# A change to a kernel

A Trainium2 kernel in Tile for eight cores. Each change is traced through the code before it is run; then its result is given, and at the end why.

## The inputs

From the reference program:

~~~python
D_MODEL = 1024
BATCH = 1
SEQ = 512
DEPTH = 2
CHUNK = 64
HEAD_DIM = 64
ROPE_THETA = 10000.0
EPS = 1e-6
NEG = -1e30
SWA_WINDOW = 128
SWA_CHUNKS = SWA_WINDOW // CHUNK
SWA_Q_HEADS = 8
SWA_KV_HEADS = 2
SWA_GROUP = SWA_Q_HEADS // SWA_KV_HEADS
SWA_WIDTH = SWA_Q_HEADS * HEAD_DIM
SWA_KV_WIDTH = SWA_KV_HEADS * HEAD_DIM
SSM_WIDTH = 256
SSM_GROUP_CH = 16
SSM_GROUPS = SSM_WIDTH // SSM_GROUP_CH
SSM_STATE = 64
SSM_DT_MIN = 1e-3
SSM_DT_MAX = 1e-1
FOX_HEADS = 4
FOX_WIDTH = FOX_HEADS * HEAD_DIM
FOX_BLOCK = 128
MIX_WIDTH = SWA_WIDTH + SSM_WIDTH + FOX_WIDTH
D_FF = 2816
IN_SIZES = (SWA_WIDTH, SWA_KV_WIDTH, SWA_KV_WIDTH, SSM_WIDTH, FOX_WIDTH, FOX_WIDTH, FOX_WIDTH, FOX_HEADS)
IN_WIDTH = sum(IN_SIZES)
IN_SPLITS = tuple(int(s) for s in np.cumsum(IN_SIZES)[:-1])
MIX_SPLITS = (SWA_WIDTH, SWA_WIDTH + SSM_WIDTH)
kernel_name = "hymba_swa_s5_fox_macaron_trunk"
~~~

The reference program's inputs, by name, type and shape, before any split over the cores:

~~~text
x: bfloat16 [1, 512, 1024]
norm_gains: bfloat16 [2, 6, 1024]
ffn1_gate: bfloat16 [2, 1024, 2816]
ffn1_up: bfloat16 [2, 1024, 2816]
ffn1_down: bfloat16 [2, 2816, 1024]
w_in: bfloat16 [2, 1024, 1796]
swa_sinks: bfloat16 [2, 8]
ssm_lambda_re: bfloat16 [2, 16, 64]
ssm_lambda_im: bfloat16 [2, 16, 64]
ssm_log_dt: bfloat16 [2, 16]
ssm_b_re: bfloat16 [2, 16, 64, 16]
ssm_b_im: bfloat16 [2, 16, 64, 16]
ssm_c_re: bfloat16 [2, 16, 16, 64]
ssm_c_im: bfloat16 [2, 16, 16, 64]
ssm_d: bfloat16 [2, 256]
ssm_glu_w: bfloat16 [2, 256, 256]
ssm_glu_b: bfloat16 [2, 256]
fox_f_bias: bfloat16 [2, 4]
mix_norm_gain: bfloat16 [2, 1024]
w_out: bfloat16 [2, 1024, 1024]
ffn2_gate: bfloat16 [2, 1024, 2816]
ffn2_up: bfloat16 [2, 1024, 2816]
ffn2_down: bfloat16 [2, 2816, 1024]
~~~

## The kernel

This version passes the check below. Parts that the changes do not touch are left out, as marked.

~~~python
import contextlib
import heapq
import math
import ml_dtypes
import numpy as np
from concourse import mybir
import concourse.bass as bass
BF = mybir.dt.bfloat16
F32 = mybir.dt.float32
AF = mybir.ActivationFunctionType
ALU = mybir.AluOpType
AX = mybir.AxisListType
W8 = ("core_a", "core_b", "hbm")
G8 = [list(range(8))]
EPS = 1e-6
NEG = -1e30
MAGIC = 12582912.0
DEPTH = 2
FT = (128, 128, 96)
class Tasks:
    HOP = 0.12
    def __init__(self, banks):
        self.free = {}
        self.now = 0.0
        self.heap = []
        self.n = 0
        self.banks = banks
        self.bank_queue = []
    def spawn(self, gen, t=None):
        ev = Event()
        self._push(self.now if t is None else t, gen, ev)
        return ev
    def _push(self, t, gen, ev):
        self.n += 1
        heapq.heappush(self.heap, (t, self.n, gen, ev))
    def run(self):
        while self.heap:
# ... lines 38 to 49 left out
            elif y == "bank":
                if self.banks:
                    self.banks -= 1
                    self._push(t, gen, ev)
                else:
                    self.bank_queue.append((t, gen, ev))
            elif y == "free":
                if self.bank_queue:
                    t2, g2, e2 = self.bank_queue.pop(0)
                    self._push(max(t, t2), g2, e2)
                else:
                    self.banks += 1
                self._push(t, gen, ev)
            else:
                for eng, dur in y:
                    if eng is not None:
# ... lines 66 to 72 left out
    def __init__(self):
        self.time = None
        self.waiters = []
    def fire(self, tasks, t):
        self.time = t
        for t2, gen, ev in self.waiters:
            tasks._push(max(t, t2), gen, ev)
def input_shard_spec():
    spec = {
        "swa_sinks": (None, W8),
        "ssm_lambda_re": (None, W8, None),
        "ssm_lambda_im": (None, W8, None),
        "ssm_log_dt": (None, W8),
        "ssm_b_re": (None, W8, None, None),
# ... lines 87 to 97 left out
def _tables():
# ... lines 99 to 118 left out
    bf = np.concatenate([cos, sin, perm, causal, restack, ind], 1).astype(ml_dtypes.bfloat16)
    ident = np.eye(128, dtype=np.float32).astype(ml_dtypes.bfloat16)
    pair = (np.arange(128)[:, None] % 32 == np.arange(128)[None, :] % 32).astype(np.float32)
    return np.ascontiguousarray(bf), np.ascontiguousarray(ident), np.ascontiguousarray(pair)
def kernel(tc, ins, outs):
    nc = tc.nc
    out = outs[0]
    bf_np, id_np, pair_np = _tables()
    bf_dram = nc.inline_tensor(bf_np, name="tab_bf")
    id_dram = nc.inline_tensor(id_np, name="tab_id")
    pair_dram = nc.inline_tensor(pair_np, name="tab_pair")
    pid = nc.sync.partition_id()
    with contextlib.ExitStack() as es:
        const = es.enter_context(tc.sbuf_pool(name="const", bufs=1))
        wp = es.enter_context(tc.sbuf_pool(name="wp", bufs=1))
        work = es.enter_context(tc.sbuf_pool(name="work", bufs=1))
        ps = es.enter_context(tc.psum_pool(name="ps", bufs=1))
        tasks = Tasks(8)
        def bank(shape, dt=F32, name="bank"):
            return ps.tile(list(shape), dt, tag="bank", bufs=8, name=name)
        def wk(shape, dt, name, s, bufs=1):
            return work.tile(list(shape), dt, tag=f"{name}_{s}", name=name, bufs=bufs)
        def fl(t):
            return t[:].rearrange("p a b -> p (a b)")
        def r8(ap):
            return ap.rearrange("p (r f) -> p r f", r=8)
        x = ins["x"]
        ng = ins["norm_gains"]
        mg = ins["mix_norm_gain"]
        ident_t = const.tile([128, 128], BF, name="ident")
        pair_t = const.tile([128, 128], F32, name="pair")
        grow = const.tile([128, 128], BF, name="grow")
        h = [const.tile([128, 2, 128], F32, name=f"h{s}") for s in range(2)]
        hx = [wk([128, 2, 128], BF, "xn", s) for s in range(2)]
        def load_x(s):
            rows = x[0, bass.ds(pid * 32 + s * 256, 32), :].rearrange("r (g q d) -> q r g d", g=2, q=4)
            for q in range(4):
                nc.sync.dma_start(out=hx[s][q * 32:(q + 1) * 32], in_=rows[q])
        nc.gpsimd.memset(grow[96:128, :], 0.0)
        load_x(0)
        nc.scalar.dma_start(out=pair_t[:], in_=pair_dram[:, :])
        nc.scalar.dma_start(out=ident_t[:], in_=id_dram[:, :])
        nc.scalar.dma_start(out=grow[0:96, :], in_=ng.rearrange("l i (k p) -> (l i k) p", p=128))
        nc.scalar.dma_start(out=grow[96:112, 0:64], in_=mg[:, 0:512].rearrange("l (r p) -> l r p", p=64))
        nc.scalar.dma_start(out=grow[96:104, 64:128], in_=mg[:, 768:1024].rearrange("l (r p) -> l r p", p=64))
        nc.scalar.dma_start(out=grow[112:116, :], in_=mg[:, 512:768].rearrange("l (k p) -> l k p", p=128))
        nc.scalar.dma_start(out=grow[116:120, :], in_=ins["ssm_glu_b"].rearrange("l (k p) -> l k p", p=128))
        load_x(1)
        ident, pair = ident_t[:], pair_t[:]
        ones_b = const.tile([128, 128], BF, name="ones_b")
        nc.vector.memset(ones_b[:], 1.0)
        negrow = const.tile([1, 64], BF, name="negrow")
        nc.vector.memset(negrow[:], NEG)
        ones_f = const.tile([33, 256], F32, name="ones_f")
        nc.vector.memset(ones_f[:], 1.0)
        mhalf = const.tile([128, 4], F32, name="mhalf")
        nc.vector.memset(mhalf[:], -0.5)
        epsv = const.tile([128, 3], F32, name="epsv")
        nc.vector.memset(epsv[:, 0:2], EPS)
        nc.vector.memset(epsv[:, 2:3], 16 * EPS)
        warm = const.tile([1, 4], F32, name="warm")
        nc.scalar.activation(warm[:], mhalf[0:1, :], AF.Exp)
        gT = const.tile([128, 120], F32, name="gT")
        hglub = const.tile([128, 4], F32, name="hglub")
        gmix = const.tile([128, 2, 8], F32, name="gmix")
        def prep_gains():
            yield "bank"
            gt_ps = bank([128, 120], BF, name="gt_ps")
            nc.tensor.transpose(gt_ps[:], grow[0:120, :], ident[0:120, 0:120])
            nc.vector.tensor_copy(gT[:], gt_ps[:])
            yield "free"
            nc.vector.tensor_scalar(hglub[:], gT[:, 116:120], 0.5, None, ALU.mult)
            for l in range(2):
                nc.gpsimd.tensor_copy(gmix[0:64, l, :], gT[0:64, 96 + 8 * l:104 + 8 * l])
                nc.gpsimd.tensor_copy(
                    gmix[64:128, l, :].rearrange("p (d t) -> p d t", t=2),
                    gT[64:128, 96 + 4 * l:100 + 4 * l].unsqueeze(2).to_broadcast([64, 4, 2]),
                )
            yield [("pe", 0.1), ("dve", 0.4)]
        def gpre(l, i):
            return gT[:, (l * 6 + i) * 8:(l * 6 + i) * 8 + 8]
        last_loads = []
        def load(**kw):
            d = nc.sync.dma_start(**kw)
            if len(last_loads) >= 3:
                tc.add_manual_dep(
                    d.ins, last_loads[-3].ins.name,
                    mybir.DependencyInfo(mybir.DependencyClass.Sync, mybir.DependencyReason.DATA),
                    reason="few weight loads in flight",
                )
            last_loads.append(d)
        def load_gpost(l, i):
            gp = wp.tile([128, 2, 128], BF, name=f"gpost{l}{i}")
            def build():
                yield "bank"
                p = bank([128, 2, 128], name="gp_ps")
                base = (l * 6 + i) * 8
                for g in range(2):
                    sel = wk([96, 128], BF, "gsel", "x", 2)
                    nc.vector.tensor_copy(
                        sel[:].rearrange("p (q r) -> p q r", q=4),
                        ident[0:96, base + 4 * g:base + 4 * g + 4].unsqueeze(2).to_broadcast([96, 4, 32]),
                    )
                    nc.tensor.matmul(p[:, g], sel[:], grow[0:96, :], start=True, stop=True)
                yield [("dve", 0.2), ("pe", 0.13)]
                nc.vector.tensor_copy(gp[:], p[:])
                yield "free"
                yield [("dve", 0.3)]
            return gp, build
        def load_ffn(l, f):
            w = {}
            for nm in ("gate", "up"):
                w[nm] = wp.tile([128, 8, 352], BF, name=f"w_{nm}{l}{f}")
            for k2 in range(2):
                for nm in ("gate", "up"):
                    src = ins[f"{f}_{nm}"][l].rearrange("(k p) c -> p k c", p=128)
                    load(out=w[nm][:, 4 * k2:4 * k2 + 4], in_=src[:, 4 * k2:4 * k2 + 4])
            wd = wp.tile([128, 3, 1024], BF, name=f"w_down{l}{f}")
            load(out=wd[:, 0:2], in_=ins[f"{f}_down"][l, 0:256].rearrange("(t p) d -> p t d", p=128))
            load(out=wd[0:96, 2], in_=ins[f"{f}_down"][l, 256:352])
            w["down"] = wd
            return w
        def load_mix(l):
            w = {}
            wi = wp.tile([128, 8, 417], BF, name=f"w_in{l}")
            src = ins["w_in"][l].rearrange("(k p) c -> p k c", p=128)
            segs = [
                (384, 32, pid * 32 + 768),
                (416, 1, pid // 2 + 1792),
                (0, 64, pid * 64),
                (64, 64, (pid // 4) * 64 + 512),
                (128, 64, (pid // 2) * 64 + 1024),
                (192, 64, (pid // 2) * 64 + 1280),
                (320, 64, (pid // 4) * 64 + 640),
                (256, 64, (pid // 2) * 64 + 1536),
            ]
            for do, n, so in segs:
                load(out=wi[:, :, do:do + n], in_=src[:, :, bass.ds(so, n)])
            w["in"] = wi
            glu = wp.tile([128, 2, 256], BF, name=f"glu{l}")
            load(out=glu[:], in_=ins["ssm_glu_w"][l].rearrange("(k p) d -> p k d", p=128))
            wo = wp.tile([128, 8, 1024], BF, name=f"w_out{l}")
            wsrc = ins["w_out"][l, 0:512].rearrange("(r p) d -> p r d", p=64)
            for r2 in range(2):
                load(out=wo[0:64, 4 * r2:4 * r2 + 4], in_=wsrc[:, 4 * r2:4 * r2 + 4])
            load(out=wo[64:128, 0:4], in_=ins["w_out"][l, 768:1024].rearrange("(r p) d -> p r d", p=64))
            wob = wp.tile([128, 2, 1024], BF, name=f"w_outb{l}")
            load(out=wob[:], in_=ins["w_out"][l, 512:768].rearrange("(k p) d -> p k d", p=128))
            w.update(out=wo, outb=wob, glu=glu)
            w["hglub"] = hglub[:, 2 * l:2 * l + 2]
            w["gmix"] = gmix[:, l, :]
            w["gmixb"] = gT[:, 112 + 2 * l:114 + 2 * l]
            return w
        def mix_state():
            w = {n: Event() for n in ("decay", "ssm", "swa", "fox")}
            w["KS"] = work.tile([64, 512], BF, name="KS")
            w["KF"] = work.tile([128, 512], BF, name="KF")
            w["V"] = work.tile([128, 4, 128], BF, name="V")
            w["Vsw"] = work.tile([128, 4, 64], BF, name="Vsw")
            w["csum"] = work.tile([128, 512], F32, tag="csum", name="csum")
            w["gst"] = work.tile([128, 2, 512], BF, tag="gst", name="gst")
            nc.gpsimd.memset(w["KF"][64:128, :], 0.0)
            nc.gpsimd.memset(w["Vsw"][64:128, 0, :], 0.0)
            return w
        raw = const.tile([128, 5, 2], BF, name="ssm_raw")
        bb = const.tile([128, 2, 2, 16], BF, name="ssm_bb")
        cb = const.tile([32, 2, 2, 64], BF, name="ssm_cb")
        draw = const.tile([33, 2, 2], BF, name="draw")
        def load_ssm():
            q = nc.scalar
            for l in range(2):
                q.dma_start(out=raw[:, 0, l:l + 1], in_=ins["ssm_lambda_re"][l].rearrange("g p -> (g p)").unsqueeze(1))
                q.dma_start(out=raw[:, 1, l:l + 1], in_=ins["ssm_lambda_im"][l].rearrange("g p -> (g p)").unsqueeze(1))
            for g in range(2):
                q.dma_start(out=raw[g * 64:(g + 1) * 64, 2], in_=ins["ssm_log_dt"][:, g].unsqueeze(0).to_broadcast([64, 2]))
            q.dma_start(out=raw[:, 3], in_=ins["swa_sinks"][:, 0].unsqueeze(0).to_broadcast([128, 2]))
            for j, nm in enumerate(("ssm_b_re", "ssm_b_im")):
                q.dma_start(out=bb[:, j], in_=ins[nm].rearrange("l g p c -> (g p) l c"))
            for j, nm in enumerate(("ssm_c_re", "ssm_c_im")):
                q.dma_start(out=cb[:, j], in_=ins[nm].rearrange("l g c p -> (g c) l p"))
            q.dma_start(out=draw[0:32, 0], in_=ins["ssm_d"].rearrange("l c -> c l"))
            q.dma_start(out=draw[32:33, 1], in_=ins["fox_f_bias"][:, 0].unsqueeze(0))
        def ssm_tiles(l):
            return dict(
                tabA=const.tile([128, 2, 512], BF, name=f"tabA{l}"),
                tabB=const.tile([128, 2, 512], BF, name=f"tabB{l}"),
                mag=const.tile([128, 1], F32, name=f"mag{l}"),
                bT=const.tile([32, 2, 128], BF, name=f"bT{l}"),
                cT=const.tile([128, 4, 32], BF, name=f"cT{l}"),
                dcol=const.tile([33, 2], F32, name=f"dcol{l}"),
                sink=const.tile([128, 2], F32, name=f"sink{l}"),
            )
        def ssm_prep(l, sp, iota):
            v = nc.vector
            dcol, sink, mag, tabA, tabB = sp["dcol"], sp["sink"], sp["mag"], sp["tabA"], sp["tabB"]
            v.tensor_copy(dcol[0:32, 0:1], draw[0:32, 0, l:l + 1])
            v.tensor_scalar(dcol[32:33, 1:2], draw[32:33, 1, l:l + 1], -1.0, None, ALU.mult)
            sc = work.tile([128, 32], F32, name="ssm_sc")
            def c(i):
                return sc[:, i:i + 1]
            LR, LI, DT, MAG, F, T0, T1, C1, S1, NR, NI, DEN, ZR, ZI = range(14)
            v.tensor_copy(sink[:, 0:1], raw[:, 3, l:l + 1])
            v.tensor_scalar(sink[:, 1:2], raw[:, 3, l:l + 1], 8.0, None, ALU.mult)
            v.tensor_scalar(c(LR), raw[:, 0, l:l + 1], -1e-4, None, ALU.min)
            v.tensor_copy(c(LI), raw[:, 1, l:l + 1])
            nc.scalar.activation(c(DT), raw[:, 2, l:l + 1], AF.Exp)
            yield [("dve", 0.4), ("act", 0.15)]
            nc.scalar.activation(mag[:], c(LR), AF.Exp, scale=c(DT))
            v.tensor_tensor(c(F), c(LI), c(DT), ALU.mult)
            v.tensor_scalar(c(F), c(F), 1.0 / (2 * math.pi), None, ALU.mult)
            yield [("act", 0.15), ("dve", 0.3)]
            v.tensor_scalar(c(T0), c(F), MAGIC, MAGIC, ALU.add, ALU.subtract)
            v.tensor_tensor(c(F), c(F), c(T0), ALU.subtract)
            yield [("dve", 0.3)]
            ang = [work.tile([128, 512], F32, tag=t_, name="ssm_ang") for t_ in ("Pf_x", "gst")]
            rnd = work.tile([128, 512], F32, tag="csum", name="ssm_rnd")
            v.tensor_scalar(ang[0][:], iota[:], c(F), 0.25, ALU.mult, ALU.add)
            yield [("dve", 0.3)]
            v.tensor_scalar(ang[1][:], iota[:], c(F), None, ALU.mult)
            yield [("dve", 0.3)]
            W = 6.283185
            for j in range(2):
                v.tensor_scalar(rnd[:], ang[j][:], MAGIC, MAGIC, ALU.add, ALU.subtract)
                yield [("dve", 0.3)]
                v.tensor_tensor(ang[j][:], ang[j][:], rnd[:], ALU.subtract)
                yield [("dve", 0.6)]
            for j in range(2):
                nc.scalar.activation(tabA[:, j], ang[j][:], AF.Sin, scale=W)
                nc.scalar.activation(c(C1 + j), ang[j][:, 1:2], AF.Sin, scale=W)
            yield [("act", 3.6)]
            v.tensor_scalar(tabB[:, 0], tabA[:, 1], -1.0, None, ALU.mult)
            yield [("dve", 0.2)]
            v.tensor_copy(tabB[:, 1], tabA[:, 0])
            v.tensor_tensor(c(NR), mag[:], c(C1), ALU.mult)
            yield [("dve", 0.3)]
            v.tensor_scalar(c(NR), c(NR), -1.0, None, ALU.add)
            v.tensor_tensor(c(NI), mag[:], c(S1), ALU.mult)
            v.tensor_tensor(c(T0), c(LR), c(LR), ALU.mult)
            v.tensor_tensor(c(T1), c(LI), c(LI), ALU.mult)
            yield [("dve", 0.3)]
            v.tensor_tensor(c(DEN), c(T0), c(T1), ALU.add)
            v.reciprocal(c(DEN), c(DEN))
            v.tensor_tensor(c(T0), c(NR), c(LR), ALU.mult)
            yield [("dve", 0.4)]
            v.scalar_tensor_tensor(c(T0), c(NI), c(LI), c(T0), ALU.mult, ALU.add)
            v.tensor_tensor(c(ZR), c(T0), c(DEN), ALU.mult)
            v.tensor_tensor(c(T0), c(NR), c(LI), ALU.mult)
# ... lines 366 to 370 left out
            bt = work.tile([128, 2, 16], F32, name="ssm_bt")
            bblk = work.tile([128, 2, 32], BF, name="ssm_bblk")
            nc.gpsimd.memset(bblk[:], 0.0)
            v.tensor_scalar(bt[:, 0], bb[:, 1, l], c(ZI), None, ALU.mult)
            v.tensor_scalar(bt[:, 1], bb[:, 0, l], c(ZI), None, ALU.mult)
            yield [("dve", 0.3)]
            for g in range(2):
                p = slice(g * 64, (g + 1) * 64)
                v.scalar_tensor_tensor(bblk[p, 0, g * 16:(g + 1) * 16], bb[p, 0, l], sc[p, ZR:ZR + 1], bt[p, 0], ALU.mult, ALU.subtract)
                v.scalar_tensor_tensor(bblk[p, 1, g * 16:(g + 1) * 16], bb[p, 1, l], sc[p, ZR:ZR + 1], bt[p, 1], ALU.mult, ALU.add)
            yield [("dve", 0.4)]
            bT, cT = sp["bT"], sp["cT"]
            nc.gpsimd.memset(cT[:], 0.0)
            for j in range(2):
                yield "bank"
                pt = bank([32, 128], BF, name="bT_ps")
                nc.tensor.transpose(pt[:], bblk[:, j, :], ident)
                yield [("pe", 0.1)]
                v.tensor_copy(bT[:, j, :], pt[:])
                yield "free"
# ... lines 391 to 418 left out
        def post_norm(z, gp, scale, eps, s):
            zg = wk([128, 256], F32, "zg", s)
            nc.vector.tensor_tensor(zg[:], fl(z), fl(gp), ALU.mult)
            r = yield from rstd(fl(z), scale / 1024.0, eps, "post", s)
            nc.vector.scalar_tensor_tensor(fl(h[s]), zg[:], r[:], fl(h[s]), ALU.mult, ALU.add)
            yield [("dve", 0.35)]
        def pre_norm_gather(g, s):
            r = yield from rstd(fl(h[s]), 1.0 / 1024.0, EPS, "pre", s)
            xn = wk([128, 2, 128], BF, "xn", s)
            nc.vector.tensor_scalar(fl(xn), fl(h[s]), r[:], None, ALU.mult)
            yield [("dve", 0.25)]
            yield "bank"
            pT = bank([128, 2, 128], BF, name="pT")
            for j in range(2):
                nc.tensor.transpose(pT[:, j], xn[:, j], ident)
            yield [("pe", 0.25)]
            xT = wk([128, 8, 32], BF, "xT", s)
            nc.vector.tensor_tensor(
                xT[:], pT[:].rearrange("p j (q r) -> p (j q) r", q=4),
                g.unsqueeze(2).to_broadcast([128, 8, 32]), ALU.mult,
            )
            yield "free"
            yield [("dve", 0.35)]
            e = wk([128, 8, 8, 32], BF, "big", s, 2)
            with tc.collective(replica_groups=G8, shared_outs=[e[:]], sems=1, stream=f"s{s}") as cc:
                cc.remote_dma_broadcast_einops(e[:], xT[:], remote_sem=cc.sems[0], repeat="R p k f -> S p R k f")
                cc.wait_inc(cc.sems[0], 16, acquire=[e[:]])
            yield [(None, 2.9)]
            return e
        def ffn(e, w, s):
            hids = []
            for t in range(3):
# ... lines 451 to 453 left out
                for j, nm in enumerate(("gate", "up")):
                    for k in range(8):
                        nc.tensor.matmul(r8(gu[0:m, j]), w[nm][:, k, t * 128:t * 128 + m], e[:, :, k, :], start=k == 0, stop=k == 7)
                        if k % 4 == 3:
                            yield [("pe", 0.53), (None, -Tasks.HOP)]
                th = wk([128, 256], F32, "th", "x", 2)
                nc.scalar.activation(th[0:m], gu[0:m, 0], AF.Tanh, scale=0.5)
                hid = wk([128, 256], BF, f"hid{t}", s)
                def act(th=th, gu=gu, hid=hid, m=m):
                    yield [("act", 0.3)]
                    nc.vector.scalar_tensor_tensor(th[0:m], th[0:m], 1.0, gu[0:m, 0], ALU.add, ALU.mult)
                    yield [("dve", 0.35)]
                    nc.vector.tensor_tensor(hid[0:m], th[0:m], gu[0:m, 1], ALU.mult)
                    yield "free"
                    yield [("dve", 0.35)]
                done = tasks.spawn(act())
                hids.append(hid)
            yield done
            zs = wk([128, 8, 8, 32], BF, "big", s, 2)
            zr = wk([128, 8, 8, 32], BF, "big", s, 2)
            for dp in range(4):
                yield "bank"
                zt = bank([128, 2, 256], name="zt")
                for d2 in range(2):
                    dt = dp * 2 + d2
                    for t in range(3):
                        m = FT[t]
                        nc.tensor.matmul(zt[:, d2], w["down"][0:m, t, dt * 128:(dt + 1) * 128], hids[t][0:m], start=t == 0, stop=t == 2)
                    yield [("pe", 0.4), (None, -Tasks.HOP)]
                dst = zs[:, :, 2 * dp:2 * dp + 2, :]
                src = zt[:].rearrange("p d (r f) -> p r d f", r=8)
                def copy(dst=dst, src=src, dp=dp):
                    if dp % 2 == 0:
                        nc.scalar.copy(dst, src)
                        yield "free"
                        yield [("act", 0.5)]
                    else:
                        nc.vector.tensor_copy(dst, src)
                        yield "free"
                        yield [("dve", 0.6)]
                done = tasks.spawn(copy())
            yield done
            with tc.collective(replica_groups=G8, shared_outs=[zr[:]], sems=1, stream=f"s{s}") as cc:
# ... lines 497 to 501 left out
            for g in range(2):
                for r in range(8):
                    nc.tensor.matmul(z[:, g], zr[:, r, 4 * g:4 * g + 4, :].rearrange("p k f -> p (k f)"), ident, start=r == 0, stop=r == 7)
            yield [("pe", 1.05)]
            yield from post_norm(z, w["gpost"], 4.0, 16 * EPS, s)
            yield "free"
        def mixer(e, w, sp, st_, s):
            wi = w["in"]
            cols = slice(s * 256, (s + 1) * 256)
            KF, KS, V, Vsw, csum, gst = (st_[n] for n in ("KF", "KS", "V", "Vsw", "csum", "gst"))
            att = wk([128, 8, 32], BF, "att", s)
            attR = wk([128, 8, 32], BF, "attR", s)
            yR = wk([32, 8, 32], BF, "yR", s)
            ev = {n: Event() for n in ("decay", "v", "qkf")}
            def proj(dst, lo, n):
                for k in range(8):
                    nc.tensor.matmul(r8(dst), wi[:, k, lo:lo + n], e[:, :, k, :], start=k == 0, stop=k == 7)
                    if k == 3:
                        yield [("pe", 0.53), (None, -Tasks.HOP)]
                yield [("pe", 0.53)]
            def decay(pc):
                if s:
                    yield st_["decay"]
                sfp = wk([33, 256], F32, "sfp", "x")
                nc.scalar.activation(sfp[32:33, :], pc[32:33, :], AF.Softplus, bias=sp["dcol"][32:33, 1:2], scale=-1.0)
                yield [("act", 2.8)]
                yield "free"
                init = 0.0 if s == 0 else csum[32:33, 255:256]
                nc.vector.tensor_tensor_scan(csum[32:33, cols], ones_f[32:33, :], sfp[32:33, :], init, ALU.mult, ALU.add)
                yield [("dve", 0.6)]
                chi = wk([33, 256], BF, "chi", "x")
                nc.vector.tensor_scalar(chi[32:33, :], csum[32:33, cols], 8.0, None, ALU.mult)
                yield [("dve", 0.2)]
                nc.vector.tensor_copy(KF[64:65, cols], chi[32:33, :])
                nc.vector.scalar_tensor_tensor(KF[96:97, cols], csum[32:33, cols], 8.0, chi[32:33, :], ALU.mult, ALU.subtract)
                yield [("dve", 0.5)]
            def ssm(uT):
                if s:
                    yield st_["ssm"]
                yield "bank"
                pbu = bank([128, 2, 256], name="pbu")
                for j in range(2):
                    nc.tensor.matmul(pbu[:, j], sp["bT"][:, j, :], uT[:], start=True, stop=True)
                yield [("pe", 0.27)]
                bu = wk([128, 2, 256], BF, "bu", "x")
                nc.scalar.copy(fl(bu), fl(pbu))
                yield "free"
                yield [("act", 0.5)]
                gin = wk([128, 2, 256], BF, "gin", "x")
                tabs = (sp["tabA"], sp["tabB"])
                for j, tab in enumerate(tabs):
                    pr = wk([128, 2, 256], BF, "pr", "x", 2)
                    nc.vector.tensor_tensor(pr[:], bu[:], tab[:, :, cols], ALU.mult)
                    nc.vector.tensor_tensor(gin[:, j], pr[:, 0], pr[:, 1], ALU.add)
                    yield [("dve", 0.55)]
                    init = 0.0 if s == 0 else gst[:, j, 255:256]
                    nc.vector.tensor_tensor_scan(gst[:, j, cols], sp["mag"][:].to_broadcast([128, 256]), gin[:, j], init, ALU.mult, ALU.add)
                    yield [("dve", 0.6)]
                yield "bank"
                py = bank([32, 256], name="py")
                for j, tab in enumerate(tabs):
                    pr = wk([128, 2, 256], BF, "pr", "x", 2)
                    nc.vector.tensor_tensor(pr[:], gst[:, :, cols], tab[:, :, cols], ALU.mult)
                    yield [("dve", 0.35)]
                    for i in range(2):
                        nc.tensor.matmul(py[:], sp["cT"][:, 2 * j + i, :], pr[:, i, :], start=j == 0 and i == 0, stop=j == 1 and i == 1)
                yield [("pe", 0.27)]
                ys = wk([32, 8, 32], BF, "ys", s)
                nc.vector.scalar_tensor_tensor(fl(ys), uT[:], sp["dcol"][0:32, 0:1], py[:], ALU.mult, ALU.add)
                yield "free"
                if s == 0:
# ... lines 573 to 580 left out
                for kt in range(2):
                    for r in range(4):
                        nc.tensor.matmul(yst[:, kt, :], restack[0:32, r, :], yR[:, kt * 4 + r, :], start=r == 0, stop=r == 3)
                yield [("pe", 0.25)]
                g1 = wk([128, 2, 32], F32, "g1", s)
                g2 = wk([128, 2, 32], F32, "g2", s)
                nc.scalar.activation(g1[:], yst[:], AF.Square)
                yield [("act", 0.2)]
                nc.vector.tensor_scalar(g1[:], g1[:], 0.044715, 1.0, ALU.mult, ALU.add)
                nc.vector.tensor_tensor(g1[:], g1[:], yst[:], ALU.mult)
                yield [("dve", 0.35)]
                nc.scalar.activation(g2[:], g1[:], AF.Tanh, scale=math.sqrt(2.0 / math.pi))
                yield [("act", 0.2)]
                yg = wk([128, 2, 32], BF, "yg", s)
                nc.vector.scalar_tensor_tensor(yg[:], g2[:], 1.0, yst[:], ALU.add, ALU.mult)
                yield "free"
                yield [("dve", 0.15)]
                yield "bank"
                pz = bank([128, 2, 32], F32, name="pz")
                for mt in range(2):
                    for kt in range(2):
                        nc.tensor.matmul(pz[:, mt, :], w["glu"][:, kt, mt * 128:(mt + 1) * 128], yg[:, kt, :], start=kt == 0, stop=kt == 1)
                yield [("pe", 0.15)]
                th = wk([128, 2, 32], F32, "thy", s)
                for mt in range(2):
                    nc.scalar.activation(th[:, mt, :], pz[:, mt, :], AF.Tanh, bias=w["hglub"][:, mt:mt + 1], scale=0.25)
                yield "free"
                yield [("act", 0.35)]
                yb = wk([128, 2, 32], F32, "yb", s)
                nc.vector.scalar_tensor_tensor(yb[:], th[:], 1.0, yg[:], ALU.add, ALU.mult)
                yield [("dve", 0.15)]
                nc.scalar.activation(sqb[:], yb[:], AF.Square)
                nc.vector.tensor_tensor(bg[:], yb[:], w["gmixb"].unsqueeze(2).to_broadcast([128, 2, 32]), ALU.mult)
                yield [("dve", 0.15)]
            def swa(pab, qk):
# ... lines 616 to 619 left out
                t2 = wk([128, 256], BF, "t2", "x")
                nc.vector.tensor_tensor(t1[:], qk[:], cos[:, cols], ALU.mult)
                yield [("pe", 0.13), ("dve", 0.2)]
                nc.vector.tensor_tensor(t2[:], pab[:, 1], sin[:, cols], ALU.mult)
                yield "free"
                yield [("dve", 0.35)]
                QS = wk([64, 256], BF, "QS", "x")
                nc.vector.tensor_tensor(QS[:], t1[0:64], t2[0:64], ALU.add)
                nc.vector.tensor_tensor(KS[:, cols], t1[64:128], t2[64:128], ALU.add)
                yield [("dve", 0.5)]
                yield "bank"
                S = bank([128, 2, 128], name="S")
# ... lines 632 to 647 left out
                P = wk([128, 2, 128], BF, "P", "x")
# ... lines 649 to 663 left out
                PT = wk([128, 2, 128], BF, "PT", "x")
# ... lines 665 to 746 left out
            QF = wk([128, 256], BF, "QF", s)
            nc.gpsimd.memset(QF[64:128, :], 0.0)
            nc.gpsimd.memset(QF[64:65, :], 1.0)
            nc.gpsimd.memset(QF[96:97, :], 1.0)
            nc.scalar.copy(QF[0:64, :], pb[0:64, :])
            nc.vector.tensor_copy(KF[0:64, cols], pb[64:128, :])
            yield "free"
            e_fox = tasks.spawn(fox(QF))
# ... lines 755 to 757 left out
            pab = bank([128, 2, 256], name="pab")
            yield from proj(pab[:, 0], 0, 128)
            qk = wk([128, 256], BF, "qk", s)
            nc.scalar.copy(qk[:], pab[:, 0])
            e_swa = tasks.spawn(swa(pab, qk), tasks.now + 0.4)
            if s == 0:
# ... lines 764 to 766 left out
            for j in range(2):
                for k in range(8):
                    for b in range(4):
                        nc.tensor.matmul(pv[b * 32:(b + 1) * 32, j, :], e[:, 4 * j + b, k, :], wi[:, k, 256:384], start=k == 0, stop=k == 7)
                yield [("pe", 0.55), (None, -Tasks.HOP)]
            yield [(None, Tasks.HOP)]
            nc.scalar.copy(fl3(V[:, 2 * s:2 * s + 2]), fl(pv))
            yield "free"
            nc.gpsimd.tensor_copy(Vsw[0:64, 2 * s:2 * s + 2], V[0:64, 2 * s:2 * s + 2, 64:128])
            lo = 1 if s == 0 else 2
            nc.gpsimd.tensor_copy(Vsw[64:128, lo:2 * s + 2], V[64:128, lo - 1:2 * s + 1, 64:128])
            yield [("act", 0.3), ("pool", 0.6)]
            ev["v"].fire(tasks, tasks.now)
            yield e_fox
# ... lines 781 to 787 left out
            ag = wk([128, 8, 32], BF, "ag", s)
            nc.vector.tensor_tensor(ag[:], attR[:], w["gmix"].unsqueeze(2).to_broadcast([128, 8, 32]), ALU.mult)
            yield [("dve", 0.35)]
            yield "bank"
            yield "bank"
            pa_, pc_ = (bank([128, 2, 128], name="po") for _ in range(2))
            def q4(ap):
                return ap.rearrange("p (g q d) -> p q g d", g=2, q=4)
            for r in range(8):
# ... lines 797 to 800 left out
                if r % 4 == 3:
                    yield [("pe", 0.8), (None, -Tasks.HOP)]
            yield e_ssm
            yield "bank"
            st = bank([128, 4], F32, name="mst")
            for r in range(8):
                for q in range(4):
                    nc.tensor.matmul(st[q * 32:(q + 1) * 32, 0:2], sqa[:, r, :], ind[:, 0:2] if r % 2 == 0 else ind[:, 2:4], start=r == 0, stop=r == 7)
            for kt in range(2):
                for q in range(4):
                    nc.tensor.matmul(st[q * 32:(q + 1) * 32, 2:3], sqb[:, kt, :], ind[:, 4:5], start=kt == 0, stop=kt == 1)
            yield [("pe", 0.5)]
            rr = wk([128, 3], F32, "rr", s)
            nc.vector.tensor_tensor(rr[:], st[:, 0:3], epsv[:], ALU.add)
            yield "free"
            rp = wk([128, 3], F32, "rp", s)
            nc.gpsimd.tensor_tensor(rp[:], rr[:], mhalf[:, 0:3], ALU.pow)
            yield "bank"
            pb_ = bank([128, 2, 128], name="po")
            for kt in range(2):
                for q in range(4):
                    nc.tensor.matmul(pb_[q * 32:(q + 1) * 32], bg[:, kt, :], q4(w["outb"][:, kt])[:, q], start=kt == 0, stop=kt == 1)
            yield [("pe", 0.27), (None, 0.8)]
            m1 = wk([128, 2, 128], F32, "m1", s)
            nc.scalar.activation(fl(m1), fl(pa_), AF.Copy, scale=rp[:, 0:1])
            yield "free"
            yield [("act", 0.35)]
            nc.vector.scalar_tensor_tensor(fl(m1), fl(pc_), rp[:, 1:2], fl(m1), ALU.mult, ALU.add)
            yield "free"
            yield [("dve", 0.35)]
            nc.vector.scalar_tensor_tensor(fl(m1), fl(pb_), rp[:, 2:3], fl(m1), ALU.mult, ALU.add)
            yield "free"
            yield [("dve", 0.35)]
            yield from post_norm(m1, w["gpost"], 1.0, EPS, s)
        def fl3(ap):
            return ap.rearrange("p a b -> p (a b)")
        def fire(event):
            event.fire(tasks, tasks.now)
            return
            yield
        tb = const.tile([128, bf_np.shape[1]], BF, name="tb")
        cos, sin = tb[:, 0:512], tb[:, 512:1024]
        perm = tb[:, 1024:1152]
        causal = tb[:, 1152:1280]
        restack = tb[:, 1280:1792].rearrange("p (r m) -> p r m", r=4)
        ind = tb[:, 1792:1800]
        W = [[], []]
        W[0].append(load_ffn(0, "ffn1"))
        load_ssm()
        nc.scalar.dma_start(out=tb[:], in_=bf_dram[:, :])
        for l in range(DEPTH):
            if l:
                W[l].append(load_ffn(l, "ffn1"))
            W[l].append(load_mix(l))
            W[l].append(load_ffn(l, "ffn2"))
        builds = []
        for l in range(DEPTH):
            for j, i in enumerate((1, 3, 5)):
                W[l][j]["gpost"], b = load_gpost(l, i)
                builds.append(b)
        iota = const.tile([128, 512], F32, name="iota")
        nc.gpsimd.iota(iota[:], [[1, 512]], base=0, channel_multiplier=0, allow_small_or_imprecise_dtypes=True)
        sps = [ssm_tiles(l) for l in range(DEPTH)]
        state = []
        def prep():
            for b in builds[:1]:
                yield from b()
            yield from ssm_prep(0, sps[0], iota)
            for b in builds[1:]:
                yield from b()
            yield from ssm_prep(1, sps[1], iota)
        prep_done = Event()
        states = {}
        def stream(s):
            nc.vector.tensor_copy(h[s][:], hx[s][:])
            e = yield from pre_norm_gather(gpre(0, 0), s)
            if s == 0:
                prepped = tasks.spawn(prep())
                prepped.waiters.append((0.0, fire(prep_done), Event()))
            for l in range(DEPTH):
                w1, wm, w2 = W[l]
                yield from ffn(e, w1, s)
                e = yield from pre_norm_gather(gpre(l, 2), s)
                yield prep_done
                if l not in states:
                    states[l] = mix_state()
                yield from mixer(e, wm, sps[l], states[l], s)
                e = yield from pre_norm_gather(gpre(l, 4), s)
                yield from ffn(e, w2, s)
                if l + 1 < DEPTH:
                    e = yield from pre_norm_gather(gpre(l + 1, 0), s)
                else:
                    hb = wk([128, 2, 128], BF, "xn", s)
                    nc.vector.tensor_copy(hb[:], h[s][:])
                    yield [("dve", 0.2)]
                    oe = wk([128, 8, 2, 128], BF, "big", s, 2)
                    with tc.collective(replica_groups=G8, shared_outs=[oe[:]], sems=1, stream=f"s{s}") as cc:
                        cc.remote_dma_broadcast_einops(oe[:], hb[:], remote_sem=cc.sems[0], repeat="R p g d -> S p R g d")
                        cc.wait_inc(cc.sems[0], 16, acquire=[oe[:]])
                    ov = out[0, s * 256:(s + 1) * 256].rearrange("(r w) (g q d) -> q w r g d", r=8, g=2, q=4)
                    for q in range(4):
                        for g in range(2):
                            eng = nc.sync if g == 0 else nc.scalar
                            eng.dma_start(out=ov[q][:, :, g], in_=oe[q * 32:(q + 1) * 32, :, g])
        E = mybir.EngineType
# ... lines 906 to 911 left out
~~~

## The check

Each version is built for the chip and then run in the instruction-level simulator with its race detector on. The run must end, and the outputs must be finite and agree with the reference within bounds. A version can fail by a data race, a semaphore race, a deadlock, NaN or inf, wrong values, a read of memory that it has not written, or a refusal by the build. The simulator fills memory that was never written with NaN and refuses most reads of bytes that still belong to an earlier tile. Tile gives a tile its slot at its first write; tiles of one tag take their slots in the order in which the code first writes them, while other ready work may be reordered; a deadlock over slots is found when the kernel is built.

## Change 1, to the kernel above

~~~diff
--- before.py
+++ after.py
@@ -149,27 +149,22 @@
         pair_t = const.tile([128, 128], F32, name="pair")
         grow = const.tile([128, 128], BF, name="grow")
         h = [const.tile([128, 2, 128], F32, name=f"h{s}") for s in range(2)]
-        hx = [wk([128, 2, 128], BF, "xn", s) for s in range(2)]
+        hx = [work.tile([32, 1024], BF, tag=t_, name="hx") for t_ in ("Pf_x", "gst")]
         def load_x(s):
-            rows = x[0, bass.ds(pid * 32 + s * 256, 32), :].rearrange("r (g q d) -> q r g d", g=2, q=4)
-            for q in range(4):
-                nc.sync.dma_start(out=hx[s][q * 32:(q + 1) * 32], in_=rows[q])
-        nc.gpsimd.memset(grow[96:128, :], 0.0)
+            nc.sync.dma_start(out=hx[s][:], in_=x[0, bass.ds(pid * 32 + s * 256, 32), :])
+        grow2 = const.tile([24, 128], BF, name="grow2")
+        nc.vector.memset(grow2[:], 0.0)
         load_x(0)
         nc.scalar.dma_start(out=pair_t[:], in_=pair_dram[:, :])
         nc.scalar.dma_start(out=ident_t[:], in_=id_dram[:, :])
         nc.scalar.dma_start(out=grow[0:96, :], in_=ng.rearrange("l i (k p) -> (l i k) p", p=128))
-        nc.scalar.dma_start(out=grow[96:112, 0:64], in_=mg[:, 0:512].rearrange("l (r p) -> l r p", p=64))
-        nc.scalar.dma_start(out=grow[96:104, 64:128], in_=mg[:, 768:1024].rearrange("l (r p) -> l r p", p=64))
-        nc.scalar.dma_start(out=grow[112:116, :], in_=mg[:, 512:768].rearrange("l (k p) -> l k p", p=128))
-        nc.scalar.dma_start(out=grow[116:120, :], in_=ins["ssm_glu_b"].rearrange("l (k p) -> l k p", p=128))
         load_x(1)
         ident, pair = ident_t[:], pair_t[:]
         ones_b = const.tile([128, 128], BF, name="ones_b")
         nc.vector.memset(ones_b[:], 1.0)
         negrow = const.tile([1, 64], BF, name="negrow")
         nc.vector.memset(negrow[:], NEG)
-        ones_f = const.tile([33, 256], F32, name="ones_f")
+        ones_f = const.tile([33, 1], F32, name="ones_f")
         nc.vector.memset(ones_f[:], 1.0)
         mhalf = const.tile([128, 4], F32, name="mhalf")
         nc.vector.memset(mhalf[:], -0.5)
@@ -178,23 +173,36 @@
         nc.vector.memset(epsv[:, 2:3], 16 * EPS)
         warm = const.tile([1, 4], F32, name="warm")
         nc.scalar.activation(warm[:], mhalf[0:1, :], AF.Exp)
-        gT = const.tile([128, 120], F32, name="gT")
+        gT = const.tile([128, 96], F32, name="gT")
+        gT2 = const.tile([128, 24], F32, name="gT2")
         hglub = const.tile([128, 4], F32, name="hglub")
         gmix = const.tile([128, 2, 8], F32, name="gmix")
         def prep_gains():
             yield "bank"
-            gt_ps = bank([128, 120], BF, name="gt_ps")
-            nc.tensor.transpose(gt_ps[:], grow[0:120, :], ident[0:120, 0:120])
+            gt_ps = bank([128, 96], BF, name="gt_ps")
+            nc.tensor.transpose(gt_ps[:], grow[0:96, :], ident[0:96, 0:96])
             nc.vector.tensor_copy(gT[:], gt_ps[:])
             yield "free"
-            nc.vector.tensor_scalar(hglub[:], gT[:, 116:120], 0.5, None, ALU.mult)
+            yield [("pe", 0.1), ("dve", 0.2)]
+        def load_gains2():
+            nc.sync.dma_start(out=grow2[0:16, 0:64], in_=mg[:, 0:512].rearrange("l (r p) -> l r p", p=64))
+            nc.sync.dma_start(out=grow2[0:8, 64:128], in_=mg[:, 768:1024].rearrange("l (r p) -> l r p", p=64))
+            nc.sync.dma_start(out=grow2[16:20, :], in_=mg[:, 512:768].rearrange("l (k p) -> l k p", p=128))
+            nc.sync.dma_start(out=grow2[20:24, :], in_=ins["ssm_glu_b"].rearrange("l (k p) -> l k p", p=128))
+        def prep_gains2():
+            yield "bank"
+            gt_ps = bank([128, 24], BF, name="gt_ps")
+            nc.tensor.transpose(gt_ps[:], grow2[:], ident[0:24, 0:24])
+            nc.vector.tensor_copy(gT2[:], gt_ps[:])
+            yield "free"
+            nc.vector.tensor_scalar(hglub[:], gT2[:, 20:24], 0.5, None, ALU.mult)
             for l in range(2):
-                nc.gpsimd.tensor_copy(gmix[0:64, l, :], gT[0:64, 96 + 8 * l:104 + 8 * l])
+                nc.gpsimd.tensor_copy(gmix[0:64, l, :], gT2[0:64, 8 * l:8 + 8 * l])
                 nc.gpsimd.tensor_copy(
                     gmix[64:128, l, :].rearrange("p (d t) -> p d t", t=2),
-                    gT[64:128, 96 + 4 * l:100 + 4 * l].unsqueeze(2).to_broadcast([64, 4, 2]),
+                    gT2[64:128, 4 * l:4 + 4 * l].unsqueeze(2).to_broadcast([64, 4, 2]),
                 )
-            yield [("pe", 0.1), ("dve", 0.4)]
+            yield [("pe", 0.1), ("dve", 0.2)]
         def gpre(l, i):
             return gT[:, (l * 6 + i) * 8:(l * 6 + i) * 8 + 8]
         last_loads = []
@@ -267,7 +275,7 @@
             w.update(out=wo, outb=wob, glu=glu)
             w["hglub"] = hglub[:, 2 * l:2 * l + 2]
             w["gmix"] = gmix[:, l, :]
-            w["gmixb"] = gT[:, 112 + 2 * l:114 + 2 * l]
+            w["gmixb"] = gT2[:, 16 + 2 * l:18 + 2 * l]
             return w
         def mix_state():
             w = {n: Event() for n in ("decay", "ssm", "swa", "fox")}
@@ -285,10 +293,9 @@
         cb = const.tile([32, 2, 2, 64], BF, name="ssm_cb")
         draw = const.tile([33, 2, 2], BF, name="draw")
         def load_ssm():
-            q = nc.scalar
-            for l in range(2):
-                q.dma_start(out=raw[:, 0, l:l + 1], in_=ins["ssm_lambda_re"][l].rearrange("g p -> (g p)").unsqueeze(1))
-                q.dma_start(out=raw[:, 1, l:l + 1], in_=ins["ssm_lambda_im"][l].rearrange("g p -> (g p)").unsqueeze(1))
+            q = nc.sync
+            q.dma_start(out=raw[:, 0], in_=ins["ssm_lambda_re"].rearrange("l g p -> (g p) l"))
+            q.dma_start(out=raw[:, 1], in_=ins["ssm_lambda_im"].rearrange("l g p -> (g p) l"))
             for g in range(2):
                 q.dma_start(out=raw[g * 64:(g + 1) * 64, 2], in_=ins["ssm_log_dt"][:, g].unsqueeze(0).to_broadcast([64, 2]))
             q.dma_start(out=raw[:, 3], in_=ins["swa_sinks"][:, 0].unsqueeze(0).to_broadcast([128, 2]))
@@ -527,7 +534,7 @@
                 yield [("act", 2.8)]
                 yield "free"
                 init = 0.0 if s == 0 else csum[32:33, 255:256]
-                nc.vector.tensor_tensor_scan(csum[32:33, cols], ones_f[32:33, :], sfp[32:33, :], init, ALU.mult, ALU.add)
+                nc.vector.tensor_tensor_scan(csum[32:33, cols], ones_f[32:33, :].to_broadcast([1, 256]), sfp[32:33, :], init, ALU.mult, ALU.add)
                 yield [("dve", 0.6)]
                 chi = wk([33, 256], BF, "chi", "x")
                 nc.vector.tensor_scalar(chi[32:33, :], csum[32:33, cols], 8.0, None, ALU.mult)
@@ -847,7 +854,8 @@
         W = [[], []]
         W[0].append(load_ffn(0, "ffn1"))
         load_ssm()
-        nc.scalar.dma_start(out=tb[:], in_=bf_dram[:, :])
+        load_gains2()
+        load(out=tb[:], in_=bf_dram[:, :])
         for l in range(DEPTH):
             if l:
                 W[l].append(load_ffn(l, "ffn1"))
@@ -865,6 +873,7 @@
         def prep():
             for b in builds[:1]:
                 yield from b()
+            yield from prep_gains2()
             yield from ssm_prep(0, sps[0], iota)
             for b in builds[1:]:
                 yield from b()
@@ -872,7 +881,10 @@
         prep_done = Event()
         states = {}
         def stream(s):
-            nc.vector.tensor_copy(h[s][:], hx[s][:])
+            for q in range(4):
+                cp = nc.vector.tensor_copy if q % 2 else nc.scalar.copy
+                cp(h[s][q * 32:(q + 1) * 32], hx[s][:].rearrange("r (g q d) -> r q g d", g=2, q=4)[:, q])
+            yield [("act", 0.5)]
             e = yield from pre_norm_gather(gpre(0, 0), s)
             if s == 0:
                 prepped = tasks.spawn(prep())
~~~

### Trace

1. The diff, hunk by hunk.
 - `hx` moves from tags `xn_0`/`xn_1`, [128,2,128], to tags `Pf_x` and `gst`, [32,1024] BF. `load_x` becomes one DMA.
 - `grow` loses rows 96:128. A new `grow2` [24,128] gets a VectorE memset.
 - `ones_f` shrinks to [33,1].
 - `gT` shrinks to 96 columns. `gT2` [128,24], `load_gains2` and `prep_gains2` are added.
 - `gmixb` moves to `gT2`.
 - `load_ssm` uses the sync queue, with merged lambda loads.
 - The decay scan broadcasts `ones_f`.
 - `tb` goes through `load`, after `load_gains2()`.
 - `prep` runs `prep_gains2` second.
 - `stream` fills `h[s]` by four copies on two engines.

2. Slot size for `hx`. A row is 1024 × 2 = 2048 bytes. `ssm_ang` under both tags is 512 × 4 = 2048, and the `gst` state is 2 × 512 × 2 = 2048. Tile sizes a tag's slot to its largest tile, so the new tiles enlarge neither tag. `const` gains 256 + 96 bytes and loses 992 in `ones_f` (a slot is padded to 32 bytes) and 96 in `gT`, so space does not grow.

3. Does the new layout put the right elements in `h`? The old load put row r, quarter q at partition q*32+r, free index (g,d). The new copy takes `rearrange("r (g q d) -> r q g d", g=2, q=4)[:, q]`, which is [32,2,128], into `h[s][q*32:(q+1)*32]`, also [32,2,128].
 - q=0: row r, columns 0..127 and 512..639 to partitions 0..31.
 - q=1: columns 128..255 and 640..767 to partitions 32..63.
 - q=3: columns 384..511 and 896..1023 to partitions 96..127.
All of `h` is covered, with the same values.

4. Are those copies legal? Each has one SBUF input at partition 0 and an output at 0, 32, 64 or 96. Dim 0 steps one row of 1024 elements, and g and d are steps inside the row (512 and 1), which is what the Trainium skill's page "SBUF — State Buffer" asks of an operand. BF to F32 conversion is ordinary for both engines. A one-input VectorE instruction cannot be the two-input "A" of the quadrant hang. ScalarE takes q=0,2 and VectorE takes q=1,3, on disjoint partitions. The readers of `h[s]` in `pre_norm_gather` follow in the code, and Tile makes them wait for both engines.

5. Can `hx` be overwritten early through the shared tags? In tag `gst` the first writes are `hx[1]` by `load_x(1)`, then `ang[1]` of layer 0, then `ang[1]` of layer 1, then the states from `mix_state`. In `Pf_x` they are `hx[0]`, then `ang[0]` twice, then the fox tiles. `hx[0]` is read at the very start of `stream(0)`, before `prep` is spawned, so its read precedes `ang[0]` in the code.

6. For `hx[1]` the question is whether `stream(1)` reaches its copies before `v.tensor_scalar(ang[1][:], ...)`. `prep` is spawned only after stream 0's first gather, which carries `yield [(None, 2.9)]`, and then runs one `build`, `prep_gains2` and several steps of `ssm_prep`. The spawn times of the streams are in left-out lines 906 to 911. Were stream 1 late, `ang[1]` would still wait for the release of `hx[1]`. That release depends only on copies whose sole inputs are the x DMA and whose outputs go to `h[1]`. No chain from `ang[1]` back to those copies is visible in the data. What remains is a small unseen risk, not a printed cycle.

7. Is every byte of `grow2` written before the transpose? `nc.vector.memset(grow2[:], 0.0)` covers 24 × 128. The DMAs write rows 0:16 columns 0:64 (2 layers × 8), rows 0:8 columns 64:128 (2 × 4), rows 16:20 (2 × 2) and rows 20:24 (2 × 2). The region rows 8:16, columns 64:128 keeps the zeros. The four regions are disjoint, and each is ordered after the memset by its overlap with it. Nothing is left unwritten.

8. Column indices after the transpose. `gT2[:, c]` holds row c.
 - `gmix[0:64, l]` takes 8l..8l+7: layer 1 takes 8..15, the old 104..111 less 96.
 - `gmix[64:128, l]` takes 4l..4l+3, at most column 7, doubled by t=2 to 8.
 - `gmixb` takes 16+2l..17+2l, so 16,17 and 18,19.
 - `hglub` takes 20:24, then 2l:2l+2.
All equal the old indices minus 96.

9. The transposes. `gt_ps` is [128,96] and [128,24], both BF. The skill's "PSUM — Partial Sum Buffer" page says a 2-byte transpose writes aligned pairs correctly for unit step and even runs; 96 and 24 are even, from a bank's start. The identities are 96×96 and 24×24, matching the contraction rows. `gpre` ends at column 11*8+8 = 96, inside `gT`, and `load_gpost` reads `grow[0:96]` only. The dropped rows 96:128 have no printed reader.

10. Is `prep_gains2` placed before its readers? It runs inside `prep`; both streams `yield prep_done` before `mixer`, and `gmix`, `gmixb` and `hglub` are read in `mixer` only. The slices taken in `load_mix` are only access patterns. Its bank token is taken once and freed once. The GpSimd copies read `gT2` in SBUF, never PSUM, and come after the VectorE write that fills it.

11. The lambda loads. `rearrange("l g p -> (g p) l")` on a shard of two layers, two groups, 64 states gives [128,2], matching `raw[:, 0]`. g and p merge because g's step is 64. The strided last dimension costs one descriptor per element: 256 small ones, far under 65,535 per engine. `draw` loads with the same form, `"l c -> c l"`. Old and new both put layer l in column l, so `raw[:, 0, l:l + 1]` reads the same values.

12. The scan. `ones_f[32:33, :].to_broadcast([1, 256])` is a step-0 source of 256 ones, as `sp["mag"][:].to_broadcast([128, 256])` is in the ssm scan. Its partition stays 32, level with `sfp[32:33]`, so no quadrant differs. No printed line reads `ones_f` at another width; part of `fox` is left out.

13. The sync queue. `load(out=tb...)` waits for the third load back, which was issued earlier on the same queue, and later loads wait on it in turn; every edge points backward. For data, the gain DMAs wait only for an early memset. The `wp` tiles have their own names, so no weight load waits for a slot. `tb`'s readers are in `mixer`, and Tile gives them a wait on the full DMA.

14. Weighing. No printed line leaves bytes unwritten, an index shifted or an operand illegal. The riskiest new access is the read of `hx[1]` in tag `gst` ahead of `ang[1]`. It is held by the slot release that depends on those copies, and by `prep` starting only after stream 0's first gather; the unseen spawn lines leave a little doubt. The forecast is a pass.

Verdict before the run: it passes the check (chance of passing: 86 in 100).

### Result

The version passed the check.

## Why change 1 passed

A near version read memory that it had not written, or went out of bounds:

~~~text
concourse.bass_interp.WorkerFailure: Worker process crashed during simulation: 1 (exit code 1), 2 (exit code 1), 3 (exit code 1), 4 (exit code 1), 5 (exit code 1), 6 (exit code 1), 7 (exit code 1), 8 (exit code 1)
Worker 1 raised ValueError: xn_113: access pattern [[8192, 4], [128, 64], [1, 128]] at element offset 0, with 2-byte elements, spans bytes [0, 16384) of each partition, counted from the tensor's first byte there, but the tensor's bytes there are [0, 512). On trn2 a run past the end does not wrap into the next partition: it lands on whatever is allocated after the tensor in the same one. Keep the access inside the tensor, or allocate one tensor that covers the whole range
[cut]
~~~

From that version to this one:

~~~diff
--- before.py
+++ after.py
@@ -150,8 +150,7 @@
         grow = const.tile([128, 128], BF, name="grow")
         h = [const.tile([128, 2, 128], F32, name=f"h{s}") for s in range(2)]
-        hx = [wk([128, 2, 128], BF, "xn", s) for s in range(2)]
+        hx = [work.tile([32, 1024], BF, tag=t_, name="hx") for t_ in ("Pf_x", "gst")]
         def load_x(s):
-            rows = x[0, bass.ds(pid * 32 + s * 256, 32), :].rearrange("r (g q d) -> q r g d", g=2, q=4)
-            nc.sync.dma_start(out=hx[s][:].rearrange("(q r) g d -> q r g d", q=4), in_=rows)
+            nc.sync.dma_start(out=hx[s][:], in_=x[0, bass.ds(pid * 32 + s * 256, 32), :])
         grow2 = const.tile([24, 128], BF, name="grow2")
         nc.vector.memset(grow2[:], 0.0)
@@ -883,5 +882,8 @@
         states = {}
         def stream(s):
-            nc.vector.tensor_copy(h[s][:], hx[s][:])
+            for q in range(4):
+                cp = nc.vector.tensor_copy if q % 2 else nc.scalar.copy
+                cp(h[s][q * 32:(q + 1) * 32], hx[s][:].rearrange("r (g q d) -> r q g d", g=2, q=4)[:, q])
+            yield [("act", 0.5)]
             e = yield from pre_norm_gather(gpre(0, 0), s)
             if s == 0:
~~~

The place most likely to break is the way x reaches `h[s]` with row r, quarter q on partition q*32+r. The near version did it inside one DMA, with the SBUF side as `hx[s][:].rearrange("(q r) g d -> q r g d", q=4)`. Its later dimension r steps whole partitions. The message shows it as `[[8192, 4], [128, 64], [1, 128]]`: r (step 256) and g (step 128) merged into 64 steps of 128 elements, read as a run along one partition, bytes [0, 16384) of a tile that has [0, 512).

The deciding rule is in the message and in the Trainium skill's DMA page: an SBUF operand takes partitions from dim 0 only. Here `nc.sync.dma_start(out=hx[s][:], in_=x[0, bass.ds(pid * 32 + s * 256, 32), :])` writes 32 partitions of 1024 elements. Then `cp(h[s][q * 32:(q + 1) * 32], ...[:, q])` moves each quarter with its own instruction, whose dim 0 is the 32 rows and whose later steps, 512 and 1, stay in the 2048-byte row. The kernel before the change was protected by its four DMAs, `out=hx[s][q * 32:(q + 1) * 32]`.

The shared tags `Pf_x` and `gst` held too: `hx[0]` is read at the start of `stream(0)`, before `prep` is spawned. For `hx[1]` the order against `ang[1]` rests on left-out lines, and the pass shows only that it held.

On a chip. No chip run of this version is shown, and a pass in the simulator leaves that open.

The trace in hindsight. The forecast was right. Steps 3 and 4 decided it: the four quarter copies cover `h`, and each operand keeps its partitions in dim 0, the rule that the near version broke. The trace's numbers recount correctly: 2048 bytes a row, 24 rows of `grow2`, columns 0 to 23 of `gT2`. Step 6 left a doubt about `hx[1]` against `ang[1]`, resting on left-out lines 906 to 911; the pass settles it for the build and the simulated run. Step 12 partly left `fox` unseen; the pass covers any read of `ones_f` there as well.

To carry over. When a load that spreads rows over partition groups is rewritten, check that every SBUF operand reaches its partitions through dim 0 alone, with one instruction or DMA per group where it cannot.
